# A change to a kernel

A Trainium2 kernel in Tile. Each change is traced through the code before it is run; then its result is given, and at the end why.

## The inputs

From the reference program:

~~~python
D_MODEL = 1024
BATCH = 1
SEQ = 512
DEPTH = 1
DEC_BATCH = 1
DEC_SEQ = 1024
PAST_LEN = 128
HEAD_DIM = 64
MIX_WIDTH = D_MODEL
ATTN_HEADS = (MIX_WIDTH // 2) // HEAD_DIM
ATTN_WIDTH = ATTN_HEADS * HEAD_DIM
GLA_HEADS = (MIX_WIDTH - ATTN_WIDTH) // HEAD_DIM
GLA_DV = HEAD_DIM
GLA_DK = HEAD_DIM // 2
GLA_KW = GLA_HEADS * GLA_DK
GLA_VW = GLA_HEADS * GLA_DV
GATE_RANK = 16
GATE_TAU = 16.0
GLA_CHUNK = 32
DIL_PAIRS = ((128, 1), (512, 4), (2048, 16))
D_FF = ((8 * D_MODEL // 3 + 127) // 128) * 128
CONV_WIDTH = 3
EPS = 1e-6
NEG = -1e30
IN_SIZES = (ATTN_WIDTH, ATTN_WIDTH, ATTN_WIDTH, GLA_KW, GLA_KW, GLA_VW, GLA_VW, GATE_RANK)
IN_WIDTH = sum(IN_SIZES)
IN_OFFSETS = [int(v) for v in np.cumsum(IN_SIZES)[:-1]]
kernel_name = "hybrid_dilated_gla_encoder"
_drawn_inputs = setup_inputs
def setup_inputs(seed: int = 0) -> dict:
    key = jax.random.key(seed)
    ks = jax.random.split(key, 20)
    nrm = lambda k, shape, s: jax.random.normal(k, shape, jnp.float32) * s
    gain = lambda k, shape: 1.0 + 0.05 * jax.random.normal(k, shape, jnp.float32)
    return {
        "x_prompt": nrm(ks[0], (BATCH, SEQ, D_MODEL), 1.0),
        "x_sample": nrm(ks[1], (DEC_BATCH, DEC_SEQ, D_MODEL), 1.0),
        "norm_mix_pre": gain(ks[2], (DEPTH, D_MODEL)),
        "w_in": nrm(ks[3], (DEPTH, D_MODEL, IN_WIDTH), D_MODEL ** -0.5),
        "w_gate_fwd": nrm(ks[4], (DEPTH, GATE_RANK, GLA_KW), GATE_RANK ** -0.5),
        "b_gate_fwd": nrm(ks[5], (DEPTH, GLA_KW), 0.1),
        "w_gate_bwd": nrm(ks[6], (DEPTH, GATE_RANK, GLA_KW), GATE_RANK ** -0.5),
        "b_gate_bwd": nrm(ks[7], (DEPTH, GLA_KW), 0.1),
        "gla_norm": gain(ks[8], (DEPTH, GLA_DV)),
        "w_out": nrm(ks[9], (DEPTH, MIX_WIDTH, D_MODEL), MIX_WIDTH ** -0.5),
        "norm_mix_post": gain(ks[10], (DEPTH, D_MODEL)),
        "norm_ffn_pre": gain(ks[11], (DEPTH, D_MODEL)),
        "w_up": nrm(ks[12], (DEPTH, D_MODEL, 2 * D_FF), D_MODEL ** -0.5),
        "conv_w": nrm(ks[13], (DEPTH, CONV_WIDTH, D_FF), CONV_WIDTH ** -0.5),
        "conv_b": nrm(ks[14], (DEPTH, D_FF), 0.02),
        "w_down": nrm(ks[15], (DEPTH, D_FF, D_MODEL), D_FF ** -0.5),
        "norm_ffn_post": gain(ks[16], (DEPTH, D_MODEL)),
    }
def setup_inputs(seed=0):
    import zlib
    import numpy as np
    out = dict(_drawn_inputs(seed))
    spreads = {}
    factors = {'conv_b': 4.963}
    for name, (base, spread) in spreads.items():
        noise = np.random.default_rng([zlib.crc32(name.encode()), seed]).standard_normal(out[name].shape)
        drawn = base * np.exp(spread * noise) if base else spread * noise
        out[name] = __import__('jax').numpy.asarray(drawn.astype(out[name].dtype))
    for name, factor in factors.items():
        out[name] = (out[name] * factor).astype(out[name].dtype)
    return out
~~~

## The kernel

This version passes the check below. Parts that the changes do not touch are left out, as marked.

~~~python
from contextlib import ExitStack
import concourse.bass as bass
import concourse.tile as tile
from concourse import mybir
from concourse._compat import with_exitstack
F32 = mybir.dt.float32
F32R = mybir.dt.float32r
BF16 = mybir.dt.bfloat16
FP16 = mybir.dt.float16
U8 = mybir.dt.uint8
ACTF = mybir.ActivationFunctionType
ALU = mybir.AluOpType
PSUM = bass.MemoryType.PSUM
D = 1024
NK = D // 128
CH = 512
HEADS = 8
DH = 64
DK = 32
RANK = 16
FF = 2816
NFB = FF // 128
EPS = 1e-6
A_STEP = 1.6
P_SCALE = 2.0 ** 14
SEQS = ((0,), (1, 2))
O_Q, O_K, O_V, O_GQ, O_GK, O_GV, O_GR = 0, 512, 1024, 1536, 1792, 2048, 2560
def _run(gen):
    for _ in gen:
        pass
def _weave(main, side, n_main, n_side):
    at = done = 0
    for cost in main:
        at += cost
        while done < min(n_side, at * n_side / n_main):
            done += next(side, n_side)
    _run(side)
def _pipeline(n, stages):
    for step in range(n + len(stages) - 1):
        for s in range(len(stages) - 1, -1, -1):
            if 0 <= step - s < n:
                stages[s](step - s)
        yield True
class _Weights:
    LOAD, HI, LO = 6, 4, 3
    EARLY = 0
    def __init__(self, tc, pool, units, width):
        self.tc, self.nc, self.pool, self.units, self.width = tc, tc.nc, pool, units, width
        self.raw, self.hi, self.parts = {}, {}, {}
        self.at = {"load": 0, "hi": 0, "lo": 0}
        self.i = 0
        self.queue = []
    def _load(self, i):
        ap, a, n = self.units[i]
        t = self.pool.tile([128, self.width], F32, name="w_raw", tag="w_raw", bufs=4)
        v = t[:, :a * n].rearrange("p (a n) -> p a n", a=a)
        self.nc.sync.dma_start(out=v, in_=ap)
        self.raw[i] = t[:, :a * n]
    def _hi(self, i):
        raw = self.raw[i]
        hi = self.pool.tile([128, self.width], F32R, name="w_hi", tag="w_hi", bufs=5)
        self.hi[i] = hi[:, :raw.shape[1]]
        self.nc.scalar.activation(out=self.hi[i], in_=raw, func=ACTF.Copy)
    def _lo(self, i):
        raw, hi = self.raw.pop(i), self.hi.pop(i)
        lo = self.pool.tile([128, self.width], F32R, name="w_lo", tag="w_lo", bufs=4)
        lo = lo[:, :raw.shape[1]]
        self.nc.vector.tensor_tensor(out=lo, in0=raw, in1=hi.bitcast(F32), op=ALU.subtract)
        self.parts[i] = tuple(t.rearrange("p (a n) -> p a n", a=self.units[i][1]) for t in (hi, lo))
    def later(self, steps, fn):
        self.queue.append((self.i + steps - 1, fn))
    def flush(self, upto=None):
        while True:
            due = [x for x in self.queue if upto is None or x[0] <= upto]
            if not due:
                return
            x = min(due, key=lambda x: x[0])
            self.queue.remove(x)
            x[1]()
    def next(self):
        i = self.i
        self.flush(i)
        last = len(self.units) - 1
        for nm, fn, ahead in (("load", self._load, self.LOAD), ("hi", self._hi, self.HI), ("lo", self._lo, self.LO)):
            while self.at[nm] <= min(i + ahead, last):
                with self.tc.high_priority(self.EARLY):
                    fn(self.at[nm])
                self.at[nm] += 1
        self.i += 1
        return self.parts.pop(i)
@with_exitstack
def encoder(ctx, tc, xp, xs, n_pre, w_in, wg, g_gla, w_out, n_post, n_ffn_pre, w_up, conv, w_down,
            n_ffn_post, ident, cums, masks, nbias, miss_keys, yp, ys):
    nc = tc.nc
    X = [xp, xs[0:CH], xs[CH:2 * CH]]
    Y = [yp, ys[0:CH], ys[CH:2 * CH]]
    const = ctx.enter_context(tc.tile_pool(name="const", bufs=1))
    gains = ctx.enter_context(tc.tile_pool(name="gains", bufs=1))
    wpool = ctx.enter_context(tc.tile_pool(name="w", bufs=1))
    act0 = ctx.enter_context(tc.tile_pool(name="act0", bufs=1))
    tmp = ctx.enter_context(tc.tile_pool(name="tmp", bufs=2))
    dense = [ctx.enter_context(tc.tile_pool(name="dense", bufs=4, space=PSUM))]
    spare = [ctx.enter_context(tc.tile_pool(name="spare", bufs=4, space=PSUM))]
    def bank(pool=spare):
        return pool[-1].tile([128, 512], F32, name="bank", tag="bank")
    LEN = [CH * len(cs) for cs in SEQS]
    QK = [[tc.dram_tile([2, 128, n], F32, name=f"qk{i}_{m}") for m in range(8)] for i, n in enumerate(LEN)]
    GQK = [[tc.dram_tile([128, n], F32, name=f"gqk{i}_{m}") for m in range(4)] for i, n in enumerate(LEN)]
    V3 = [tc.dram_tile([HEADS, n, 3 * DH], BF16, name=f"v3{i}") for i, n in enumerate(LEN)]
    GV = [tc.dram_tile([n, 512], F32, name=f"gv{i}") for i, n in enumerate(LEN)]
    SG = [tc.dram_tile([n, 512], F32, name=f"sg{i}") for i, n in enumerate(LEN)]
    LR = [tc.dram_tile([n, RANK], F32, name=f"lr{i}") for i, n in enumerate(LEN)]
    MX = [tc.dram_tile([2, D, CH], F32, name=f"mx{c}") for c in range(3)]
    X1 = [tc.dram_tile([CH, D], F32, name=f"x1{c}") for c in range(3)]
    idt = const.tile([128, 128], F32, name="idt")
    nc.sync.dma_start(out=idt, in_=ident)
    neg_half = const.tile([128, 8], F32, name="neg_half")
    nc.vector.memset(neg_half, -0.5)
    def gain_row(pool, src, tag):
        t = pool.tile([128, D], F32, name=tag, tag=tag, bufs=1)
        nc.sync.dma_start(out=t, in_=src.unsqueeze(0).to_broadcast([128, D]))
        nc.scalar.activation(out=t, in_=t, func=ACTF.Copy, scale=32.0)
        return t
    g_pre = gain_row(gains, n_pre, "g0")
    units = []
    def tm_unit(w, k0, nk, c0, n):
        return (w[k0 * 128:(k0 + nk) * 128, c0:c0 + n].rearrange("(k p) c -> p k c", p=128), nk, n)
    def fm_units(w, c0):
        for k0 in range(0, NK, 4):
            units.append(tm_unit(w, k0, 4, c0, 128))
    FM = [O_Q + 128 * m for m in range(4)] + [O_K + 128 * m for m in range(4)] \
        + [O_GQ, O_GQ + 128, O_GK, O_GK + 128]
    TM = [(O_V, 512, 1), (O_GV, 512, 1), (O_GR, 264, 2), (O_GR + 264, 264, 2)]
    GROUPS = [range(i, i + 3) for i in range(0, 18, 3)] + [range(18, 22)]
    ORDER = []
    for gi, g in enumerate(GROUPS):
        for j, b in enumerate(g):
            ORDER.append(("up", b))
            if j == 0 and gi:
                ORDER.append(("down", gi - 1))
    ORDER.append(("down", len(GROUPS) - 1))
    def units_fm():
        for c0 in FM:
            fm_units(w_in, c0)
    def units_tm(blocks):
        for c0, n, nk in blocks:
            for k0 in range(0, NK, nk):
                units.append(tm_unit(w_in, k0, nk, c0, n))
    def units_outproj():
        for half in range(2):
            for k0 in range(NK):
                units.append(tm_unit(w_out, k0, 1, half * 512, 512))
    def units_ffn(order):
        for kind, i in order:
            if kind == "up":
                fm_units(w_up, i * 128)
                fm_units(w_up, FF + i * 128)
            else:
                for half in range(2):
                    for k0 in GROUPS[i]:
                        units.append(tm_unit(w_down, k0, 1, half * 512, 512))
    units_fm()
    units_tm(TM)
# ... lines 164 to 173 left out
    W = _Weights(tc, wpool, units, 2 * 264)
    later = W.later
    def mm3(out, xa, xb, start, stop):
        (ah, al), (bh, bl) = xa, xb
        nc.tensor.matmul(out, ah, bh, start=start, stop=False)
        nc.tensor.matmul(out, ah, bl, start=False, stop=False)
        nc.tensor.matmul(out, al, bh, start=False, stop=stop)
    def split_psum(ps, hi, lo, scale=1.0):
        nc.scalar.activation(out=hi, in_=ps, func=ACTF.Copy, scale=scale)
        if scale == 1.0:
            nc.vector.tensor_tensor(out=lo, in0=ps, in1=hi.bitcast(F32), op=ALU.subtract)
        else:
            nc.vector.scalar_tensor_tensor(out=lo, in0=ps, scalar=scale, in1=hi.bitcast(F32),
                                           op0=ALU.mult, op1=ALU.subtract)
    def inv_sqrt(out, src, add):
        nc.gpsimd.tensor_scalar(out=out, in0=src, scalar1=add, scalar2=None, op0=ALU.add)
        nc.gpsimd.tensor_tensor(out=out, in0=out, in1=neg_half[:, :out.shape[1]], op=ALU.pow)
    xpool = []
    def inv_rms(src):
        junk = xpool[-1].tile([128, D], BF16, name="junk", tag="junk", bufs=1)
        ss = tmp.tile([128, 1], F32, name="ss", tag="ss", bufs=8)
        nc.scalar.activation(out=junk, in_=src, func=ACTF.Square, accum_out=ss)
        r = tmp.tile([128, 1], F32, name="rstd", tag="rstd", bufs=8)
        inv_sqrt(r, ss, D * EPS)
        return r
    def act_pair(pool, nm):
        return tuple(pool.tile([128, NK, CH], F32R, name=f"{nm}{s}", tag=f"{nm}{s}") for s in "hl")
    def norm_T(tiles, gain, dst):
        st = {}
        def load(i):
            st[i] = xpool[-1].tile([128, D], F32, name="xin", tag="xin", bufs=4)
            nc.sync.dma_start(out=st[i], in_=tiles[i][0])
        def stats(i):
            st[i, "r"] = inv_rms(st[i])
        def norm(i):
            nc.vector.scalar_tensor_tensor(out=st[i], in0=st[i], scalar=st.pop((i, "r")), in1=gain,
                                           op0=ALU.mult, op1=ALU.mult)
        def turn(i):
            x = st.pop(i)
            st[i] = [bank(), bank()]
            for kk in range(NK):
                nc.tensor.transpose(st[i][kk // 4][:, kk % 4 * 128:(kk % 4 + 1) * 128],
                                    x[:, kk * 128:(kk + 1) * 128], idt)
        def out(i):
            d0 = tiles[i][1]
            for j, b in enumerate(st.pop(i)):
                split_psum(b.rearrange("p (k t) -> p k t", k=4),
                           *(x[:, 4 * j:4 * j + 4, d0:d0 + 128] for x in dst))
        yield from _pipeline(len(tiles), [load, stats, norm, turn, out])
    def rows(src, t):
        return src[t * 128:(t + 1) * 128, :]
    def where(c):
        return (0, 0) if c == 0 else (1, (c - 1) * CH)
    def store_fm(c, m, ps):
        seq, o0 = where(c)
        if m < 8:
            t = tmp.tile([128, 2, CH], F32R, name="stq", tag="two")
            split_psum(ps, t[:, 0], t[:, 1], -0.125 if m < 4 else 1.0)
            nc.sync.dma_start(out=QK[seq][m][:, :, o0:o0 + CH].rearrange("s p t -> p s t"),
                              in_=t.bitcast(F32))
        else:
            o = stage.tile([128, CH], F32, name="sto", tag="sto", bufs=4)
            nc.scalar.activation(out=o, in_=ps, func=ACTF.Copy)
            nc.sync.dma_start(out=GQK[seq][m - 8][:, o0:o0 + CH], in_=o)
    def store_tm(c, j, t, ps):
        seq, o0 = where(c)
        r = slice(o0 + t * 128, o0 + (t + 1) * 128)
        if j == 0:
            v3 = stage.tile([128, HEADS, 3, DH], BF16, name="v3t", tag="v3t", bufs=3)
            res = stage.tile([128, HEADS, DH], F32, name="vres", tag="sto", bufs=4)
# ... lines 244 to 250 left out
        elif j == 1:
            o = stage.tile([128, CH], F32, name="sto", tag="sto", bufs=4)
            nc.scalar.activation(out=o, in_=ps, func=ACTF.Copy)
            nc.sync.dma_start(out=GV[seq][r, :], in_=o)
        else:
            c0, n = (0, 264) if j == 2 else (264, 248)
            o = stage.tile([128, 264], F32, name="stg", tag="sto", bufs=4)
# ... lines 258 to 262 left out
            if j == 3:
                l = stage.tile([128, RANK], F32, name="stlr", tag="stlr", bufs=4)
                nc.scalar.activation(out=l, in_=ps[:, n:n + RANK], func=ACTF.Copy)
                nc.sync.dma_start(out=LR[seq][r, :], in_=l)
    def gemm_fm(outs):
        for k0 in range(0, NK, 4):
            wh, wl = W.next()
            for hT, ps in outs:
                for k in range(4):
                    mm3(ps, (wh[:, k, :], wl[:, k, :]), tuple(hT[s][:, k0 + k, :] for s in range(2)),
                        k0 + k == 0, k0 + k == NK - 1)
            if k0 + 4 < NK:
                yield len(outs)
    def gemm_tm(src, nkt, nk, n, done):
        ps = None
        for k0 in range(0, nkt, nk):
            wh, wl = W.next()
            ps = ps or [bank(dense) for _ in range(4)]
            for t in range(4):
                for k in range(nk):
                    mm3(ps[t][:, :n], tuple(src(s, k0 + k, t) for s in range(2)), (wh[:, k, :], wl[:, k, :]),
                        k0 + k == 0, k0 + k == nkt - 1)
                if k0 + nk >= nkt:
                    done(t, ps[t])
            yield True
    def inproj_fm(chunks):
        for m in range(len(FM)):
            outs = [(hT, bank(dense)) for _, hT in chunks]
            yield from gemm_fm(outs)
            for (c, _), (_, ps) in zip(chunks, outs):
                later(1, lambda c=c, m=m, ps=ps: store_fm(c, m, ps))
            yield len(outs)
    def inproj_tm(c, hT, blocks):
        for j in blocks:
            _, n, nk = TM[j]
            yield from gemm_tm(lambda s, k, t: hT[s][:, k, t * 128:(t + 1) * 128], NK, nk, n,
                               lambda t, ps: store_tm(c, j, t, ps))
    def attention(seq):
        cs = SEQS[seq]
        T = CH * len(cs)
# ... lines 303 to 306 left out
        with ExitStack() as es:
            hp = es.enter_context(tc.tile_pool(name=f"ah{seq}", bufs=nbuf, side="right"))
            up = es.enter_context(tc.tile_pool(name=f"au{seq}", bufs=2, side="right"))
            heads, st, pts, pvs = {}, {}, {}, {}
            def load(h):
                bias = hp.tile([128, bw], F32, name="bias", tag="bias")
                nc.sync.dma_start(out=bias, in_=nbias[h, :, 0:bw])
                qs = hp.tile([128, T], F32R, name="qs", tag="qs")
                kk = hp.tile([128, 2, T], F32R, name="kk", tag="kk")
                v = hp.tile([128, nkt, 3 * DH], BF16, name="v", tag="v")
# ... lines 317 to 323 left out
            def bias_ranges(qt, k0, k1):
                own = (qt + 1) * 128 if qt < 2 else 0
                if k0 < own:
                    e = min(k1, own)
                    yield k0, e, (0, 128)[qt] + k0
                    k0 = e
                if k0 < k1:
                    yield k0, k1, 384 + k0 - qt * 128 + 256
            def scores(h, qt, k0, k1, last):
                _, qs, kk, _ = heads[h]
                ps = bank()
                q = qs[:, qt * 128:(qt + 1) * 128]
                nc.tensor.matmul(ps[:, :k1 - k0], q, kk[:, 0, k0:k1], start=True, stop=False)
                nc.tensor.matmul(ps[:, :k1 - k0], q, kk[:, 1, k0:k1], start=False, stop=True)
                st[h, qt, k0] = ps
            def reduce(h, qt, k0, k1, last):
                bias = heads[h][0]
                miss = ph_sb[:, seq * 32 + h * nkt + qt:seq * 32 + h * nkt + qt + 1]
                if k0 == first[qt]:
                    st[h, qt] = up.tile([128, T + 1], F32, name="t", tag="t", bufs=3)
# ... lines 344 to 347 left out
                for a, b, col in bias_ranges(qt, k0, k1):
                    m = up.tile([128, 1], F32, name="m", tag="m", bufs=8)
# ... lines 350 to 355 left out
            def expo(h, qt):
                t, m = st[h, qt]
                kf = first[qt]
                den = up.tile([128, 1], F32, name="den", tag="den", bufs=4)
                nc.scalar.activation(out=t[:, kf:], in_=t[:, kf:], func=ACTF.Exp, scale=-1.0, bias=m, accum_out=den)
                st[h, qt] = (t, den)
            def part_hi(h, qt):
                t, den = st[h, qt]
                kf = first[qt]
                rs = up.tile([128, 1], F32, name="rs", tag="rs", bufs=4)
                nc.vector.reciprocal(out=rs, in_=den)
                nc.vector.tensor_scalar(out=rs, in0=rs, scalar1=P_SCALE, scalar2=None, op0=ALU.mult)
                ph = up.tile([128, T], FP16, name="ph", tag="ph")
                nc.scalar.activation(out=ph[:, kf:], in_=t[:, kf:T], func=ACTF.Copy, scale=rs)
                st[h, qt] = (t, rs, ph)
            def part_lo(h, qt):
                t, rs, ph = st[h, qt]
                kf = first[qt]
                pl = up.tile([128, T], FP16, name="pl", tag="pl")
                nc.vector.scalar_tensor_tensor(out=pl[:, kf:], in0=t[:, kf:T], scalar=rs, in1=ph[:, kf:],
                                               op0=ALU.mult, op1=ALU.subtract)
                st[h, qt] = (ph, pl)
            def turn(h, qt):
                if qt % 2 == 0:
                    pts[h, qt // 2] = tuple(up.tile([128, nkt, 256], FP16, name=f"pt{s}", tag=f"pt{s}")
                                            for s in range(2))
                o = (qt % 2) * 128
                kf = first[qt]
                for p, pt in zip(st.pop((h, qt)), pts[h, qt // 2]):
                    nc.sync.dma_start_transpose(out=pt[:, kf // 128:, o:o + 128], in_=p[:, kf:])
# ... lines 386 to 399 left out
            def out(h, qp):
                ps = pvs.pop((h, qp))
                a = up.tile([DH, 256], F32, name="oa", tag="oa")
                o2 = up.tile([DH, 2, 256], F32R, name="o2", tag="o2")
                nc.scalar.activation(out=a, in_=ps[DH:128, :256], func=ACTF.Copy, scale=1.0 / P_SCALE)
                nc.vector.scalar_tensor_tensor(out=a, in0=ps[0:DH, :256], scalar=1.0 / P_SCALE, in1=a,
                                               op0=ALU.mult, op1=ALU.add)
                nc.scalar.activation(out=o2[:, 0], in_=a, func=ACTF.Copy)
                nc.vector.tensor_tensor(out=o2[:, 1], in0=a, in1=o2[:, 0].bitcast(F32), op=ALU.subtract)
                c, q0 = cs[qp * 256 // CH], qp * 256 % CH
                nc.sync.dma_start(out=MX[c][:, h * DH:(h + 1) * DH, q0:q0 + 256].rearrange("s p t -> p s t"),
                                  in_=o2.bitcast(F32))
# ... lines 412 to 440 left out
    def gla(seq, hb):
        cs = SEQS[seq]
        T = CH * len(cs)
        nt, ncq = T // 128, T // 64
        with ExitStack() as es:
            big = es.enter_context(tc.tile_pool(name=f"gb{seq}{hb}", bufs=1, side="right"))
            qin = big.tile([128, nt, 2, 128], F32, name="qin")
            kin = big.tile([128, nt, 2, 128], F32, name="kin")
            U = big.tile([128, 2 * ncq, 64], F32, name="u")
            R = big.tile([128, 2 * ncq, 64], F32, name="r")
            Hs = big.tile([128, 2, 2 * ncq], F32, name="hs")
            def both(x, i):
                j = 2 * ncq - 1 - i
                return x[:, i:j + 1:j - i]
            with tc.tile_pool(name=f"gs{seq}{hb}", bufs=1, side="right") as sm:
                wgt = sm.tile([RANK + 1, 2, 128], F32, name="wgt", tag="wgt")
                nc.sync.dma_start(out=wgt, in_=wg[:, hb])
                for ci, c in enumerate(cs):
                    t0, tok = 4 * ci, slice(ci * CH, (ci + 1) * CH)
                    lr = sm.tile([128, 4, RANK], F32, name="lr", tag="lr")
                    gq = sm.tile([128, 4, 128], F32, name="gq", tag="gq")
                    gk = sm.tile([128, 4, 128], F32, name="gk", tag="gk")
                    gv = sm.tile([128, 4, 256], F32, name="gv", tag="gv")
                    lrT = sm.tile([32, CH], F32, name="lrT", tag="lrT")
# ... lines 465 to 482 left out
                    e = sm.tile([128, 2, 512], F32, name="e", tag="e")
                    m = sm.tile([128, 2, 512], F32, name="m", tag="m")
                    hi = sm.tile([128, 2, 512], F32R, name="lah", tag="lah")
                    lo = sm.tile([128, 2, 512], F32R, name="lal", tag="lal")
# ... lines 487 to 506 left out
                    ep = sm.tile([128, 4, 2, 128], F32, name="ep", tag="e")
                    en = sm.tile([128, 4, 2, 128], F32, name="en", tag="m")
# ... lines 509 to 525 left out
                    kt = sm.tile([128, 4, 256], F32, name="kt", tag="kt")
# ... lines 527 to 531 left out
                    for t in range(4):
                        for q in range(2):
                            pr = slice(q * 64, (q + 1) * 64)
                            for d in range(2):
                                o = slice((2 * t + d) * 64, (2 * t + d + 1) * 64)
                                for h in range(4):
                                    nc.tensor.matmul(ub[q][h * 32:(h + 1) * 32, o],
# ... lines 539 to 543 left out
                    for q in range(2):
                        src = ub[q].rearrange("p (t d v) -> p t d v", t=4, d=2)
                        for d in range(2):
                            i0 = d * ncq + 2 * t0 + q
                            nc.scalar.activation(out=U[:, i0:i0 + 7:2], in_=src[:, :, d], func=ACTF.Copy)
                    yield True
            n = ncq - 1
            pair = big.tile([128, 2, n], F32, name="pair")
            nc.vector.tensor_tensor(out=pair, in0=Hs[:, :, 1:2 * n:2], in1=Hs[:, :, 2:2 * n + 1:2], op=ALU.add)
            nc.scalar.activation(out=pair, in_=pair, func=ACTF.Exp, scale=1.0 / 16)
            dec = pair.rearrange("p d n -> p (d n)")
            yield True
            with tc.tile_pool(name=f"go{seq}{hb}", bufs=2, side="right") as sm:
                q = both(U, 0)
                for s in range(n):
                    j = 2 * n - 1 - s
                    nc.vector.tensor_tensor(out=both(R, s + 1), in0=q, op=ALU.mult,
                                            in1=dec[:, s:j + 1:j - s].unsqueeze(2).to_broadcast([128, 2, 64]))
                    if s < n - 1:
                        q = sm.tile([128, 2, 64], F32, name="qs", tag="qs")
                        nc.vector.tensor_tensor(out=q, in0=both(R, s + 1), in1=both(U, s + 1), op=ALU.add)
                    if s % 4 == 3:
                        yield True
                yield True
                at = [sm.tile([128, 2, 2, 4, 64], F32, name=f"at{i}", bufs=1) for i in range(2)]
                for a in at:
                    nc.gpsimd.memset(a, 0.0)
                for t0 in range(0, nt, 2):
                    c, r0 = cs[t0 // 4], t0 % 4 * 128
                    gv = sm.tile([128, 2, 256], F32, name="gv", tag="gv")
                    sg = sm.tile([128, 2, 256], F32, name="sg", tag="sg")
                    for x, src in ((gv, GV), (sg, SG)):
                        nc.sync.dma_start(out=x, in_=src[seq][t0 * 128:t0 * 128 + 256, hb * 256:(hb + 1) * 256].rearrange(
                            "(t p) v -> p t v", p=128))
                    ab = [bank() for _ in range(4)]
                    for t in range(2):
                        for d in range(2):
                            o = slice((2 * t + d) * 64, (2 * t + d + 1) * 64)
                            for q in range(2):
                                tok = slice(q * 64, (q + 1) * 64)
                                for h in range(4):
                                    hr = slice(h * 32, (h + 1) * 32)
                                    nc.tensor.matmul(ab[h][tok, o], kin[hr, t0 + t, d, tok], qin[hr, t0 + t, d, tok],
                                                     start=True, stop=True)
                    yield True
                    a = at[t0 // 2 % 2]
                    for h in range(4):
                        s4 = ab[h][:, 0:256].rearrange("p (t d i) -> p t d i", t=2, d=2)
                        for d in range(2):
                            nc.vector.copy_predicated(a[:, d, :, h], mk[:, d, :].unsqueeze(1).to_broadcast([128, 2, 64]),
                                                      s4[:, :, d])
                    s = sm.tile([128, 2, 4, 64], F32, name="asum", tag="asum")
                    yield True
                    nc.gpsimd.tensor_tensor(out=s, in0=a[:, 0], in1=a[:, 1], op=ALU.add)
                    yield True
                    ob = [bank() for _ in range(4)]
                    for t in range(2):
                        for q in range(2):
                            tok = slice(q * 64, (q + 1) * 64)
                            ci = 2 * (t0 + t) + q
                            dirs = [(0, ci)] * (ci > 0) + [(1, ncq + ci)] * (ci < ncq - 1)
                            for h in range(4):
                                nc.tensor.matmul(ob[h][tok, t * 64:(t + 1) * 64], s[tok, t, h, :],
                                                 gv[tok, t, h * 64:(h + 1) * 64], start=True, stop=False)
                            for i, (d, x) in enumerate(dirs):
                                for h in range(4):
                                    hr = slice(h * 32, (h + 1) * 32)
                                    nc.tensor.matmul(ob[h][tok, t * 64:(t + 1) * 64], qin[hr, t0 + t, d, tok],
                                                     R[hr, x, :], start=False, stop=i == len(dirs) - 1)
                    yield True
                    sq = sm.tile([128, 2, 4, 64], F32, name="sq", tag="sq", bufs=1)
                    on = sm.tile([128, 2, 4, 64], F32, name="on", tag="on")
                    ss = sm.tile([128, 8], F32, name="gss", tag="gss")
                    o4 = [ob[h][:, 0:128].rearrange("p (t v) -> p t v", t=2) for h in range(4)]
                    for h in range(4):
                        nc.scalar.activation(out=sq[:, :, h], in_=o4[h], func=ACTF.Square)
                    yield True
                    nc.vector.tensor_reduce(out=ss, in_=sq.rearrange("p t h v -> p (t h) v"),
                                            axis=mybir.AxisListType.X, op=ALU.add)
                    inv_sqrt(ss, ss, DH * EPS)
                    yield True
                    s2 = ss.rearrange("p (t h) -> p t h", t=2)
                    for h in range(4):
                        nc.vector.tensor_tensor(out=on[:, :, h], in0=o4[h], op=ALU.mult,
                                                in1=s2[:, :, h:h + 1].to_broadcast([128, 2, 64]))
                    nc.gpsimd.tensor_tensor(out=on, in0=on, in1=sg.rearrange("p t (h v) -> p t h v", h=4),
                                            op=ALU.mult)
                    yield True
                    yield True
                    b = bank()
                    onf = on.rearrange("p t h v -> p t (h v)")
                    for j in range(2):
                        for t in range(2):
# ... lines 637 to 639 left out
                    m2 = sm.tile([128, 2, 2, 256], F32R, name="m2", tag="m2")
# ... lines 641 to 645 left out
    def mixers(seq):
        for _ in attention(seq):
            yield A_STEP
        for hb in range(2):
            yield from gla(seq, hb)
    def load_mix(c, mT):
        for s in range(2):
            nc.sync.dma_start(out=mT[s].bitcast(F32), in_=MX[c][s].rearrange("(k p) t -> p k t", p=128))
    def post(t, y, gain, res, dst):
        x = xpool[-1].tile([128, D], F32, name="xres", tag="xin", bufs=4)
        nc.sync.dma_start(out=x, in_=rows(res, t))
        r = inv_rms(y)
        def apply():
            nc.vector.scalar_tensor_tensor(out=y, in0=y, scalar=r, in1=gain, op0=ALU.mult, op1=ALU.mult)
            nc.vector.tensor_tensor(out=x, in0=x, in1=y, op=ALU.add)
            nc.sync.dma_start(out=rows(dst, t), in_=x)
        later(2, apply)
    def y_tiles(pool):
        return [pool.tile([128, D], F32, name=f"y{t}", tag=f"y{t}") for t in range(4)]
    def outproj(c, mT, pool, gain):
        y = y_tiles(pool)
        for half in range(2):
            def done(t, ps):
                nc.scalar.activation(out=y[t][:, half * 512:(half + 1) * 512], in_=ps, func=ACTF.Copy)
                if half:
                    later(1, lambda: post(t, y[t], gain, X[c], X1[c]))
            yield from gemm_tm(lambda s, k, t: mT[s][:, k, t * 128:(t + 1) * 128], NK, 1, 512, done)
    def x_tiles(c):
        return [(rows(X[c], t), t * 128) for t in range(4)]
    def own_tiles(c):
        return [(rows(X1[c], t), t * 128) for t in range(4)]
    class Mlp:
        def __init__(self, chunks, two, gain):
            self.chunks, self.two, self.gain = chunks, two, gain
            self.y = [y_tiles(pool) for *_, pool in chunks]
            self.f = {}
        def up(self, b):
            cw = cvt[:, b, :]
            n = len(self.chunks)
            f = [tuple(fpool.tile([128, CH], F32R, name=f"f{s}{b % 4}", tag=f"f{s}{b % 4}") for s in "hl")
                 for _, _, fpool, _ in self.chunks]
            self.f[b] = f
            two = [self.two.tile([128, 2, CH], F32, name="ya", tag="two") for _ in range(n)]
            pas = [bank(dense) for _ in range(n)]
            yield from gemm_fm([(c[1], pa) for c, pa in zip(self.chunks, pas)])
            def conv(i):
                pa, ya = pas[i], two[i][:, 0]
                def tap(j, out, src):
                    nc.vector.scalar_tensor_tensor(out=out, in0=src, scalar=cw[:, j:j + 1], in1=out,
                                                   op0=ALU.mult, op1=ALU.add)
                nc.scalar.activation(out=ya, in_=pa, func=ACTF.Identity, scale=cw[:, 1:2], bias=cw[:, 3:4])
                tap(0, ya[:, 1:], pa[:, :CH - 1])
                tap(2, ya[:, :CH - 1], pa[:, 1:])
                if i:
                    tap(0, ya[:, 0:1], pas[i - 1][:, CH - 1:])
                if i + 1 < n:
                    tap(2, ya[:, CH - 1:], pas[i + 1][:, 0:1])
            c0 = (2.0 / 3.141592653589793) ** 0.5
            def poly(i):
                ya, s = two[i][:, 0], two[i][:, 1]
                nc.scalar.activation(out=s, in_=ya, func=ACTF.Square)
                nc.vector.scalar_tensor_tensor(out=s, in0=s, scalar=1.0 / 0.044715, in1=ya, op0=ALU.add, op1=ALU.mult)
            def gelu(i):
                ya, s = two[i][:, 0], two[i][:, 1]
                nc.scalar.activation(out=s, in_=s, func=ACTF.Tanh, scale=c0 * 0.044715)
                nc.vector.scalar_tensor_tensor(out=s, in0=s, scalar=1.0, in1=ya, op0=ALU.add, op1=ALU.mult)
            def each(steps, fn):
                for i in range(n):
                    later(steps, lambda i=i: fn(i))
            each(1, conv)
            each(2, poly)
            each(3, gelu)
            yield n
            pgs = [bank(dense if i == 0 else spare) for i in range(n)]
            yield from gemm_fm([(c[1], pg) for c, pg in zip(self.chunks, pgs)])
            def prod(i):
                s, fh = two[i][:, 1], f[i][0]
                nc.vector.scalar_tensor_tensor(out=s, in0=s, scalar=0.5, in1=pgs[i], op0=ALU.mult, op1=ALU.mult)
                nc.scalar.activation(out=fh, in_=s, func=ACTF.Copy)
            def rest(i):
                nc.vector.tensor_tensor(out=f[i][1], in0=two[i][:, 1], in1=f[i][0].bitcast(F32), op=ALU.subtract)
            each(2, prod)
            each(3, rest)
            yield n
        def down(self, g):
            blocks = GROUPS[g]
            for half in range(2):
                cols = slice(half * 512, (half + 1) * 512)
                ws = []
                for i, (c, *_) in enumerate(self.chunks):
                    ps = [bank(spare if i else dense) for _ in range(4)]
                    def mm(t, k):
                        x = tuple(self.f[blocks[k]][i][s][:, t * 128:(t + 1) * 128] for s in range(2))
                        mm3(ps[t], x, tuple(w[:, 0, :] for w in ws[k]), k == 0, k == len(blocks) - 1)
                    def done(t):
                        y = self.y[i][t]
                        if g == 0:
                            nc.scalar.activation(out=y[:, cols], in_=ps[t], func=ACTF.Copy)
                        else:
                            nc.vector.tensor_tensor(out=y[:, cols], in0=ps[t], in1=y[:, cols], op=ALU.add)
                        if g == len(GROUPS) - 1 and half:
                            later(1, lambda c=c: post(t, y, self.gain, X1[c], Y[c]))
                    for k in range(len(blocks)):
                        if i == 0:
                            ws.append(W.next())
                        for t in range(4):
                            if i == 0:
                                mm(t, k)
                                if k == len(blocks) - 1:
                                    done(t)
                        if i == 0:
                            yield True
                    if i:
                        for t in range(4):
                            for k in range(len(blocks)):
                                mm(t, k)
                            done(t)
                            yield len(blocks) / 4
        def run(self, order):
            for kind, i in order:
                yield from (self.up(i) if kind == "up" else self.down(i))
    stage_y = ExitStack()
    with tc.tile_pool(name="stage", bufs=2) as stage, tc.tile_pool(name="act1", bufs=1) as act1:
        xpool.append(stage)
        early = ExitStack()
        h0 = act_pair(early.enter_context(tc.tile_pool(name="early", bufs=1)), "c")
        _run(norm_T(x_tiles(0), g_pre, h0))
        gg = stage.tile([128, 512], F32, name="gg", tag="gg", bufs=1)
        nc.sync.dma_start(out=gg.rearrange("p (h v) -> p h v", h=HEADS),
                          in_=g_gla.unsqueeze(0).unsqueeze(0).to_broadcast([128, HEADS, DH]))
        nc.scalar.activation(out=gg, in_=gg, func=ACTF.Copy, scale=0.5 * 8.0)
        cf = stage.tile([128, 264], F32, name="cf", tag="sto", bufs=4)
        cm = const.tile([128, 2, 132], F32R, name="cm")
        nc.sync.dma_start(out=cf, in_=cums.rearrange("p d n -> p (d n)"))
        nc.vector.tensor_copy(out=cm.rearrange("p d n -> p (d n)"), in_=cf)
        ph_sb = const.tile([128, 96], F32, name="ph_sb")
        nc.sync.dma_start(out=ph_sb, in_=miss_keys)
        mk = const.tile([128, 2, 64], U8, name="mk")
        mf = stage.tile([128, 2, 64], F32, name="mf", tag="sto", bufs=4)
        nc.sync.dma_start(out=mf, in_=masks)
        nc.vector.tensor_copy(out=mk, in_=mf)
        cvt = const.tile([128, NFB, 4], F32, name="cvt")
        nc.sync.dma_start(out=cvt, in_=conv)
        def main1():
            yield from inproj_fm([(0, h0)])
            yield from inproj_tm(0, h0, range(4))
        h1 = act_pair(act0, "a")
        h2 = act_pair(act1, "b")
        def side1():
            yield from norm_T(x_tiles(1), g_pre, h1)
            yield from norm_T(x_tiles(2), g_pre, h2)
# ... lines 797 to 800 left out
        def main2():
            yield from inproj_fm([(1, h1), (2, h2)])
            yield from inproj_tm(1, h1, range(4))
            yield from inproj_tm(2, h2, range(1))
        mT = []
        def side2():
            yield from mixers(0)
            mT.append(act_pair(act0, "a"))
            load_mix(0, mT[0])
        _weave(main2(), side2(), 77, 149)
        g_fpre = gain_row(gains, n_ffn_pre, "g0")
        y0 = stage_y.enter_context(tc.tile_pool(name="y0", bufs=1, side="right"))
        _run(outproj(0, mT[0], y0, g_post))
        hT = act_pair(act0, "a")
        def after(n, gen):
            for _ in range(n):
                yield True
            yield from gen
# ... lines 819 to 821 left out
    with tc.tile_pool(name="y", bufs=1) as ypool, tc.tile_pool(name="f", bufs=1) as fpool:
        late = ctx.enter_context(ExitStack())
        box = {}
        def side3():
            yield from mixers(1)
            box["act2"] = late.enter_context(tc.tile_pool(name="act2", bufs=1, side="right"))
            box["y2"] = late.enter_context(tc.tile_pool(name="y2", bufs=1, side="right"))
            xpool.append(box["y2"])
            box["mT1"] = act_pair(box["act2"], "c")
            load_mix(1, box["mT1"])
            box["g"] = gain_row(box["y2"], n_ffn_post, "g2")
        m0 = Mlp([(0, hT, fpool, ypool)], tmp, None)
        _weave(m0.run(ORDER[:-1]), side3(), 118, 343)
        m0.gain = g_fpost = box["g"]
        act2, y2 = box["act2"], box["y2"]
        mT2 = act_pair(act0, "a")
# ... lines 838 to 844 left out
        f2 = late.enter_context(tc.tile_pool(name="f2", bufs=1, side="right"))
        two = late.enter_context(tc.tile_pool(name="two", bufs=2, side="right"))
        _run(Mlp([(1, hA, fpool, y2), (2, hB, f2, ypool)], two, g_fpost).run(ORDER))
        W.flush()
def _tables():
    import numpy as np
    pos = np.arange(128)
    half = pos // 32
    cums = np.zeros((128, 2, 132), np.float32)
    for i in range(128):
        c0, m = i // 64 * 64, i // 64 * 64 + 32
# ... lines 856 to 864 left out
    for x in range(4):
        cums[half == x, :, 128 + x] = 1.0
    j, i = (pos % 64)[:, None], np.arange(64)[None]
    masks = np.stack([j <= i, j >= i], axis=1).astype(np.float32)
    slopes = 2.0 ** -np.arange(1, HEADS + 1, dtype=np.float64)
    def table(q, d):
        mult = (d <= 64) & (d >= np.where(q < 64, 0, -64))
        mult = mult.astype(np.int64) + ((d % 4 == 0) & (d <= 256) & (d >= np.where(q < 256, 0, -256)))
        mult = mult + ((d % 16 == 0) & (d >= 0))
        nb = slopes[:, None, None] * np.abs(d)[None] - np.log(np.maximum(mult, 1))[None]
        return np.where(mult[None] > 0, nb, 1e30)
    p = pos[:, None]
    nb = np.concatenate([table(p, np.arange(128)[None] - p), table(p + 128, np.arange(256)[None] - p - 128),
                         table(p + 512, np.arange(1280)[None] - 256 - p)], axis=2).astype(np.float32)
    miss = []
    for S in (512, 1024):
        w = np.zeros((HEADS, S))
        for r in (1, 4, 16):
            l = np.arange(S) // r
            for delta in range(1, 65):
                ok = (l // 64 * 64 + delta < S // r) & (l + delta >= S // r)
                w += ok[None] * np.exp(-slopes[:, None] * delta * r)
        w = np.where(w > 0, -np.log(np.where(w > 0, w, 1.0)), 1e30)
        miss.append(w.reshape(HEADS, S // 128, 128).transpose(2, 0, 1).reshape(128, -1))
    return np.eye(128, dtype=np.float32), cums, masks, nb, np.concatenate(miss, axis=1).astype(np.float32)
def kernel(**inputs):
    import numpy as np
    import concourse.bacc as _bacc
    from concourse.bass_utils import run_bass_kernel_spmd as _run_spmd
    a = {k: np.asarray(v) for k, v in inputs.items()}
    gates = [np.concatenate([a[f"w_gate_{s}"][0], a[f"b_gate_{s}"]], axis=0).reshape(RANK + 1, 2, 1, 128)
             for s in ("fwd", "bwd")]
    wg = np.concatenate(gates, axis=2)
    conv = np.concatenate([a["conv_w"][0], a["conv_b"]], axis=0).reshape(4, NFB, 128).transpose(2, 1, 0)
    ident, cums, masks, nbias, miss = _tables()
    args = [
        ("x_prompt", a["x_prompt"][0]), ("x_sample", a["x_sample"][0]), ("norm_mix_pre", a["norm_mix_pre"][0]),
# ... lines 902 to 908 left out
    for name, v in args:
        v = np.ascontiguousarray(v)
        arrays[f"in_{name}_dram"] = v
        aps.append(nc.dram_tensor(f"in_{name}_dram", v.shape, mybir.dt.from_np(v.dtype), kind="ExternalInput").ap())
    for i, n in enumerate((CH, 2 * CH)):
        aps.append(nc.dram_tensor(f"out_{i}_dram", (n, D), F32, kind="ExternalOutput").ap())
# ... lines 915 to 920 left out
~~~

## The check

Each version is built for the chip and then run in the instruction-level simulator with its race detector on. The run must end, and the outputs must be finite and agree with the reference within bounds. A version can fail by a data race, a semaphore race, a deadlock, NaN or inf, wrong values, a read of memory that it has not written, or a refusal by the build. The simulator fills memory that was never written with NaN and refuses most reads of bytes that still belong to an earlier tile. Tile gives a tile its slot at its first write; tiles of one tag take their slots in the order in which the code first writes them, while other ready work may be reordered; a deadlock over slots is found when the kernel is built. The race detector takes semaphore waits and drains, with what follows from them, as order. Queue order serves between TensorE's matmuls and transposes, except in the row-tile case below; on another engine it does not order a compute instruction's write after an earlier compute instruction's read, whatever the distance. It also counts as data races, when nothing orders them, two engines on one PSUM bank and 32-partition quadrant, reads included; two matmuls from different row tiles of one tiling mode into one bank and quadrant; and two Pool instructions in which different Q7 cores both read or both write the same 16 partitions, the cores being counted from each operand's start partition. A wait on an engine's compute instruction covers its earlier compute instructions. Most reads of SBUF or PSUM bytes last written under another tensor's name are refused, padding included.

## Change 1, to the kernel above

~~~diff
--- before.py
+++ after.py
@@ -119,7 +119,6 @@
     def gain_row(pool, src, tag):
         t = pool.tile([128, D], F32, name=tag, tag=tag, bufs=1)
         nc.sync.dma_start(out=t, in_=src.unsqueeze(0).to_broadcast([128, D]))
-        nc.scalar.activation(out=t, in_=t, func=ACTF.Copy, scale=32.0)
         return t
     g_pre = gain_row(gains, n_pre, "g0")
     units = []
@@ -185,16 +184,19 @@
         else:
             nc.vector.scalar_tensor_tensor(out=lo, in0=ps, scalar=scale, in1=hi.bitcast(F32),
                                            op0=ALU.mult, op1=ALU.subtract)
-    def inv_sqrt(out, src, add):
-        nc.gpsimd.tensor_scalar(out=out, in0=src, scalar1=add, scalar2=None, op0=ALU.add)
+    def inv_sqrt(out, src, scale, add):
+        nc.gpsimd.tensor_scalar(out=out, in0=src, scalar1=scale, scalar2=add, op0=ALU.mult, op1=ALU.add)
         nc.gpsimd.tensor_tensor(out=out, in0=out, in1=neg_half[:, :out.shape[1]], op=ALU.pow)
     xpool = []
+    def square_sum(src, ss):
+        junk = xpool[-1].tile([128, D], BF16, name="junk", tag="junk", bufs=1)
+        nc.scalar.activation(out=junk[:, :src.shape[1]], in_=src, func=ACTF.Square, accum_out=ss)
+    def small():
+        return tmp.tile([128, 1], F32, name="small", tag="small", bufs=16)
     def inv_rms(src):
-        junk = xpool[-1].tile([128, D], BF16, name="junk", tag="junk", bufs=1)
-        ss = tmp.tile([128, 1], F32, name="ss", tag="ss", bufs=8)
-        nc.scalar.activation(out=junk, in_=src, func=ACTF.Square, accum_out=ss)
-        r = tmp.tile([128, 1], F32, name="rstd", tag="rstd", bufs=8)
-        inv_sqrt(r, ss, D * EPS)
+        ss, r = small(), small()
+        square_sum(src, ss)
+        inv_sqrt(r, ss, 1.0 / D, EPS)
         return r
     def act_pair(pool, nm):
         return tuple(pool.tile([128, NK, CH], F32R, name=f"{nm}{s}", tag=f"{nm}{s}") for s in "hl")
@@ -565,9 +567,6 @@
                     if s % 4 == 3:
                         yield True
                 yield True
-                at = [sm.tile([128, 2, 2, 4, 64], F32, name=f"at{i}", bufs=1) for i in range(2)]
-                for a in at:
-                    nc.gpsimd.memset(a, 0.0)
                 for t0 in range(0, nt, 2):
                     c, r0 = cs[t0 // 4], t0 % 4 * 128
                     gv = sm.tile([128, 2, 256], F32, name="gv", tag="gv")
@@ -586,15 +585,13 @@
                                     nc.tensor.matmul(ab[h][tok, o], kin[hr, t0 + t, d, tok], qin[hr, t0 + t, d, tok],
                                                      start=True, stop=True)
                     yield True
-                    a = at[t0 // 2 % 2]
+                    s = sm.tile([128, 2, 4, 64], F32, name="asum", tag="asum")
                     for h in range(4):
                         s4 = ab[h][:, 0:256].rearrange("p (t d i) -> p t d i", t=2, d=2)
-                        for d in range(2):
-                            nc.vector.copy_predicated(a[:, d, :, h], mk[:, d, :].unsqueeze(1).to_broadcast([128, 2, 64]),
-                                                      s4[:, :, d])
-                    s = sm.tile([128, 2, 4, 64], F32, name="asum", tag="asum")
-                    yield True
-                    nc.gpsimd.tensor_tensor(out=s, in0=a[:, 0], in1=a[:, 1], op=ALU.add)
+                        nc.vector.tensor_tensor(out=s[:, :, h], in0=s4[:, :, 0], op=ALU.mult,
+                                                in1=diag2.unsqueeze(1).to_broadcast([128, 2, 64]))
+                        nc.vector.copy_predicated(s[:, :, h], after_mask.unsqueeze(1).to_broadcast([128, 2, 64]),
+                                                  s4[:, :, 1])
                     yield True
                     ob = [bank() for _ in range(4)]
                     for t in range(2):
@@ -620,15 +617,13 @@
                     yield True
                     nc.vector.tensor_reduce(out=ss, in_=sq.rearrange("p t h v -> p (t h) v"),
                                             axis=mybir.AxisListType.X, op=ALU.add)
-                    inv_sqrt(ss, ss, DH * EPS)
-                    yield True
-                    s2 = ss.rearrange("p (t h) -> p t h", t=2)
-                    for h in range(4):
-                        nc.vector.tensor_tensor(out=on[:, :, h], in0=o4[h], op=ALU.mult,
-                                                in1=s2[:, :, h:h + 1].to_broadcast([128, 2, 64]))
-                    nc.gpsimd.tensor_tensor(out=on, in0=on, in1=sg.rearrange("p t (h v) -> p t h v", h=4),
-                                            op=ALU.mult)
-                    yield True
+                    inv_sqrt(ss, ss, 4.0 / DH, 4.0 * EPS)
+                    yield True
+                    for t in range(2):
+                        for h in range(4):
+                            nc.vector.scalar_tensor_tensor(
+                                out=on[:, t, h], in0=o4[h][:, t], scalar=ss[:, 4 * t + h:4 * t + h + 1],
+                                in1=sg[:, t, h * 64:(h + 1) * 64], op0=ALU.mult, op1=ALU.mult)
                     yield True
                     b = bank()
                     onf = on.rearrange("p t h v -> p t (h v)")
@@ -651,24 +646,35 @@
     def load_mix(c, mT):
         for s in range(2):
             nc.sync.dma_start(out=mT[s].bitcast(F32), in_=MX[c][s].rearrange("(k p) t -> p k t", p=128))
-    def post(t, y, gain, res, dst):
-        x = xpool[-1].tile([128, D], F32, name="xres", tag="xin", bufs=4)
-        nc.sync.dma_start(out=x, in_=rows(res, t))
-        r = inv_rms(y)
-        def apply():
-            nc.vector.scalar_tensor_tensor(out=y, in0=y, scalar=r, in1=gain, op0=ALU.mult, op1=ALU.mult)
-            nc.vector.tensor_tensor(out=x, in0=x, in1=y, op=ALU.add)
-            nc.sync.dma_start(out=rows(dst, t), in_=x)
-        later(2, apply)
+    class Post:
+        def __init__(self, t, y, gain, res, dst):
+            self.t, self.y, self.gain, self.res, self.dst = t, y, gain, res, dst
+            self.ss = []
+        def half(self, i):
+            y = self.y[:, i * 512:(i + 1) * 512]
+            self.ss.append(small())
+            square_sum(y, self.ss[i])
+            nc.vector.tensor_tensor(out=y, in0=y, in1=self.gain[:, i * 512:(i + 1) * 512], op=ALU.mult)
+            if i == 0:
+                return
+            res = xpool[-1].tile([128, D], F32, name="xres", tag="xin", bufs=4)
+            nc.sync.dma_start(out=res, in_=rows(self.res, self.t))
+            r = small()
+            nc.gpsimd.tensor_tensor(out=r, in0=self.ss[0], in1=self.ss[1], op=ALU.add)
+            inv_sqrt(r, r, 1.0 / D, EPS)
+            for cols in (slice(0, 512), slice(512, 1024)):
+                x = res[:, cols]
+                nc.vector.scalar_tensor_tensor(out=x, in0=self.y[:, cols], scalar=r, in1=x, op0=ALU.mult, op1=ALU.add)
+                nc.sync.dma_start(out=rows(self.dst, self.t)[:, cols], in_=x)
     def y_tiles(pool):
         return [pool.tile([128, D], F32, name=f"y{t}", tag=f"y{t}") for t in range(4)]
     def outproj(c, mT, pool, gain):
         y = y_tiles(pool)
+        posts = [Post(t, y[t], gain, X[c], X1[c]) for t in range(4)]
         for half in range(2):
             def done(t, ps):
                 nc.scalar.activation(out=y[t][:, half * 512:(half + 1) * 512], in_=ps, func=ACTF.Copy)
-                if half:
-                    later(1, lambda: post(t, y[t], gain, X[c], X1[c]))
+                later(1, lambda half=half: posts[t].half(half))
             yield from gemm_tm(lambda s, k, t: mT[s][:, k, t * 128:(t + 1) * 128], NK, 1, 512, done)
     def x_tiles(c):
         return [(rows(X[c], t), t * 128) for t in range(4)]
@@ -678,7 +684,7 @@
         def __init__(self, chunks, two, gain):
             self.chunks, self.two, self.gain = chunks, two, gain
             self.y = [y_tiles(pool) for *_, pool in chunks]
-            self.f = {}
+            self.f, self.posts = {}, {}
         def up(self, b):
             cw = cvt[:, b, :]
             n = len(self.chunks)
@@ -743,8 +749,10 @@
                             nc.scalar.activation(out=y[:, cols], in_=ps[t], func=ACTF.Copy)
                         else:
                             nc.vector.tensor_tensor(out=y[:, cols], in0=ps[t], in1=y[:, cols], op=ALU.add)
-                        if g == len(GROUPS) - 1 and half:
-                            later(1, lambda c=c: post(t, y, self.gain, X1[c], Y[c]))
+                        if g == len(GROUPS) - 1:
+                            if half == 0:
+                                self.posts[i, t] = Post(t, y, self.gain, X1[c], Y[c])
+                            later(1, lambda i=i, half=half: self.posts[i, t].half(half))
                     for k in range(len(blocks)):
                         if i == 0:
                             ws.append(W.next())
@@ -773,17 +781,18 @@
         gg = stage.tile([128, 512], F32, name="gg", tag="gg", bufs=1)
         nc.sync.dma_start(out=gg.rearrange("p (h v) -> p h v", h=HEADS),
                           in_=g_gla.unsqueeze(0).unsqueeze(0).to_broadcast([128, HEADS, DH]))
-        nc.scalar.activation(out=gg, in_=gg, func=ACTF.Copy, scale=0.5 * 8.0)
         cf = stage.tile([128, 264], F32, name="cf", tag="sto", bufs=4)
         cm = const.tile([128, 2, 132], F32R, name="cm")
         nc.sync.dma_start(out=cf, in_=cums.rearrange("p d n -> p (d n)"))
         nc.vector.tensor_copy(out=cm.rearrange("p d n -> p (d n)"), in_=cf)
         ph_sb = const.tile([128, 96], F32, name="ph_sb")
         nc.sync.dma_start(out=ph_sb, in_=miss_keys)
-        mk = const.tile([128, 2, 64], U8, name="mk")
-        mf = stage.tile([128, 2, 64], F32, name="mf", tag="sto", bufs=4)
-        nc.sync.dma_start(out=mf, in_=masks)
-        nc.vector.tensor_copy(out=mk, in_=mf)
+        diag2 = const.tile([128, 64], F32, name="diag2")
+        nc.sync.dma_start(out=diag2, in_=masks[:, 0])
+        after_mask = const.tile([128, 64], U8, name="after_mask")
+        mf = stage.tile([128, 64], F32, name="mf", tag="sto", bufs=4)
+        nc.sync.dma_start(out=mf, in_=masks[:, 1])
+        nc.vector.tensor_copy(out=after_mask, in_=mf)
         cvt = const.tile([128, NFB, 4], F32, name="cvt")
         nc.sync.dma_start(out=cvt, in_=conv)
         def main1():
@@ -865,7 +874,7 @@
     for x in range(4):
         cums[half == x, :, 128 + x] = 1.0
     j, i = (pos % 64)[:, None], np.arange(64)[None]
-    masks = np.stack([j <= i, j >= i], axis=1).astype(np.float32)
+    masks = np.stack([1.0 + (j == i), j > i], axis=1).astype(np.float32)
     slopes = 2.0 ** -np.arange(1, HEADS + 1, dtype=np.float64)
     def table(q, d):
         mult = (d <= 64) & (d >= np.where(q < 64, 0, -64))
~~~

### Trace

1. Hunks in order.
 - `gain_row` loses its ×32 ACT pass.
 - `inv_sqrt` gains `scale`. `small()` (tag "small", 16 slots) replaces "ss" and "rstd" (8 each). `square_sum` uses `junk[:, :width]`.
 - gla drops the two `at` tiles and the Pool add. `s` is built by a Vector multiply with `diag2` and a `copy_predicated` with `after_mask`, reading banks `ab`.
 - The gla norm becomes 8 `scalar_tensor_tensor` ops reading `ob`, `ss` and `sg`, without the Pool multiply. Two yields per `t0` trip go.
 - `post` becomes class `Post` with `half(0)` and `half(1)`; `outproj` and `Mlp.down` call it.
 - `gg` loses its ×4. `mk` becomes `diag2` (F32) and `after_mask` (U8). `_tables` changes `masks`.

2. Do the scales balance? Old row norm: 32·g·(ss + 1024·eps)^-0.5. New: g·(ss/1024 + eps)^-0.5, and sqrt(1024) = 32, so equal. Old gla: 0.5·8·g·(ss + 64·eps)^-0.5. New: g·(4·ss/64 + 4·eps)^-0.5 = 0.5·8·g·(ss + 64·eps)^-0.5. Equal. Every printed call of `inv_sqrt` passes four arguments: `inv_rms`, gla and `Post.half`.

3. Pool operands: `tensor_scalar` with two immediates on SBUF, then the same `pow` with `neg_half[:, :1]` or `[:, :8]`, written by the memset. No PSUM operand reaches Pool. The add `in0=self.ss[0], in1=self.ss[1]` is SBUF with all operands starting at partition 0, so each core stays on its own 16 partitions.

4. Mask values. Old: `a[:,0]` held scores of direction 0 where j<=i, `a[:,1]` those of direction 1 where j>=i, and `s` was the sum. New, three cases for key j and query i:
 - j<i: `diag2` = 1, `after_mask` = 0, so s = S0. Old: S0 + 0.
 - j>i: overwritten with S1. Old: 0 + S1.
 - j=i: 2·S0, where the old value was S0 + S1.
 Are S0 and S1 equal on the diagonal? `ep` and `en` are [128,4,2,128], one pair per direction, beside a `cums` table per direction; if they are exp(+c) and exp(-c) of one c, the factors cancel at one token and both directions give q·k. The lines forming `qin` and `kin` are left out, so this rests on the names and shapes. The reference's scale for both directions is a plain sum, so 2·q·k would agree to rounding.

5. Can the unused triangle spoil `s`? S0 at j>i is multiplied by 1 and then overwritten by a predicated copy, which selects and does no arithmetic with it. Even a large value would vanish. It was never fed to the matmul.

6. Who writes `s` before PE reads it? The multiply writes `s[:, :, h]`, [128,2,64], for h = 0..3, covering all 512 elements. `s4[:, :, 0]` and `s4[:, :, 1]` come from `ab[h][tok, o]` with o = 0, 64, 128, 192 and tok 0:64, 64:128, so columns 0:256 are written on all 128 partitions. The copy follows on the same engine and overlaps bytes of the multiply; Tile tracks that dependency and places the wait. Each Vector op has one PSUM tensor input, which is the limit the Trainium skill's PSUM page gives (a second one reads as zeros).

7. `diag2` is DMA-written from `masks[:, 0]`, [128,64]. `mf` from `masks[:, 1]`, converted 0/1 to U8. `np.stack` of a float and a bool array gives float, then float32. Both are set up before `side2` starts the mixers. Closed.

8. The gla norm indices. `ss` is reduced from "(t h)", so column 4t+h is right. `o4[h][:, t]` is [128,64], `sg[:, t, h*64:(h+1)*64]` and `on[:, t, h]` match. `in0` is PSUM, `in1` and the scalar SBUF, all starting at partition 0. `sg` came by DMA. PE's later transposes of `onf` depend on Vector alone now. Closed.

9. `Post` order. In `outproj`, `done` at half 0 queues `posts[t].half(0)` with key `self.i`; eight `W.next` calls later half 1 queues `half(1)`. The queue picks the smallest key, the first on ties, so `ss` has index 0 before 1. The lambda binds `half=half`; `t` is a parameter of `done`. In `Mlp.down`, `i=i, half=half` are bound, `Post` is made at half 0 and `self.gain` is read then. For `m0` the last down is outside `ORDER[:-1]`, and `m0.gain` is set before it.

10. Is y touched between? `half(0)` scales columns 0:512 by gain after squaring; half 1 and `done` write only 512:1024. In the last group the addition into `cols` comes before `half` is queued. Squares are taken before the gain, as `inv_rms(y)` did. The result is y·g·r + x. Both halves go to `dst` by separate DMAs from disjoint columns. The last `half(1)` calls run at `W.flush()`. Each new call runs no later than the old `apply`, so `X1` is complete at least as early for the flush in lines left out.

11. Slots of "small". The worst printed case is the last `Mlp` with two chunks: eight `ss[0]` tiles are held after half 0. Then each `half(1)` takes two (ss1, r) and returns three once `r` has been used. Trip 1 holds 10, later ones less if releases keep up; 16 suffices. Would a strict ring deadlock? Tile 24 (r of the last t) would take the slot of tile 8, its own `ss[0]`, which the add reads. But slots are taken from a free pool, so r takes any released slot, such as those of trips one to six. With m0's last down, at most about 8 are held plus short-lived norm ones. No cycle follows.

12. Other tags. "xin" (4) is allocated and used up inside one `half(1)`. "junk" has one slot, written by ACT alone. Space: const gains 192 bytes (256 + 64 against 128), and `go` loses 8 KiB.

13. Fewer yields. `_weave(main2(), side2(), 77, 149)`: nt = 4 gives 2 trips × 2 hb × 2 = 8 fewer, about 141 if 149 was exact. Exhaustion adds `n_side`, ending the loop cleanly. Does `mT` (tag "a") then come before h1's last read? Main's costs: 12·4 = 48, then 24 for `inproj_tm(1)`, so h1 is last read before at = 72. On that count the side runs out when at·149/77 > 141, at 73. On that count it is just after. Even slightly earlier, `load_mix` would wait for h1's release while other ready work is issued. `side3` ends 16 steps earlier and takes nothing main still holds.

14. Races: `y` read by ACT, then overwritten by Vector, and the `ab`/`ob` reads by Vector after PE, are all ordered by Tile's tracking per tile and bank. Removing the Pool steps removes crossings only.

15. Weighing: no fault follows from printed lines. The riskiest new accesses are the long-held `self.ss[0]` tiles, closed by `bufs=16` against 8 held with a free pool, and the doubled diagonal, which rests on the cancellation in step 4. The forecast is that the version passes.

Verdict before the run: it passes the check (chance of passing: 83 in 100).

### Result

The version passed the check.

## Why change 1 passed

A near version deadlocked:

~~~text
DeadlockException: Deadlock detected!
Tile xin_13628 (needed by I-13629, InstDMACopy from kernel.py::207) is waiting for a slot of tag 'xin' (without tag= or offset=, a tile's tag is its name) of pool 'y2' (bufs=4); all of that tag's slots are held by xres_13569, xres_13575, xres_13581, xres_13587.
Tile w_hi_14242 (needed by I-14243, InstActivation from kernel.py::63) is waiting for a slot of tag 'w_hi' (without tag= or offset=, a tile's tag is its name) of pool 'w' (bufs=5); all of that tag's slots are held by w_hi_14066, w_hi_14084, w_hi_14102, w_hi_14120, w_hi_14212.
[cut]
~~~

From that version to this one:

~~~diff
--- before.py
+++ after.py
@@ -657,12 +657,12 @@
             nc.vector.tensor_tensor(out=y, in0=y, in1=self.gain[:, i * 512:(i + 1) * 512], op=ALU.mult)
             if i == 0:
-                self.x = xpool[-1].tile([128, D], F32, name="xres", tag="xin", bufs=4)
-                nc.sync.dma_start(out=self.x, in_=rows(self.res, self.t))
                 return
+            res = xpool[-1].tile([128, D], F32, name="xres", tag="xin", bufs=4)
+            nc.sync.dma_start(out=res, in_=rows(self.res, self.t))
             r = small()
             nc.gpsimd.tensor_tensor(out=r, in0=self.ss[0], in1=self.ss[1], op=ALU.add)
             inv_sqrt(r, r, 1.0 / D, EPS)
             for cols in (slice(0, 512), slice(512, 1024)):
-                x = self.x[:, cols]
+                x = res[:, cols]
                 nc.vector.scalar_tensor_tensor(out=x, in0=self.y[:, cols], scalar=r, in1=x, op0=ALU.mult, op1=ALU.add)
                 nc.sync.dma_start(out=rows(self.dst, self.t)[:, cols], in_=x)
~~~

The easiest place to break was the residual tile in `Post.half`. It shares tag `xin` (4 slots) with the `xin` tiles that `norm_T` loads. Here `res` is allocated and filled by DMA only after `if i == 0: return`. In code order both halves of `y` are written by then, so what remains in that order is `r`, two Vector updates and two stores. In code order no matmul, and no other `xin` tile, stands between that load and the stores that free the slot.

The near version allocated and loaded `self.x` in `half(0)` and kept it until `half(1)`. Four row blocks then hold all four slots across the matmuls of the second column half. Its message shows this: `xin_13628`, loaded by `norm_T`'s DMA, waits while `xres_13569`, `xres_13575`, `xres_13581` and `xres_13587` hold the tag in pool `y2`. A `w_hi` tile also waits, with all five of its slots held. The message is cut, so the link that keeps the `xres` tiles held is not shown.

The deciding rule, from the stated Tile behaviour and the message, is that a tile takes its slot at its first write, in code order within the tag. The kernel before the change kept to the same pattern: `post` was queued only under `if half:`.

On a chip. No chip run of this version is shown, and a pass in the simulator leaves that open.

The trace in hindsight. The forecast was right. Step 12 decided it: `xin` is "allocated and used up inside one `half(1)`", which is what the near version broke. It was closed in one clause, and step 15 ranked the `small` slots and the doubled diagonal as riskiest instead. Step 4 rested on left-out `qin` and `kin` lines, and step 13 on 149 being the exact side count. The pass settles that the diagonal agrees within bounds, that 16 `small` slots build without a cycle, and that the shorter side streams do not deadlock.

To carry over. When a final step is split into an early and a late half, check for each tile whether its first write moves before work that must still run to free it, and whether another producer shares its tag's slots meanwhile.
